# A change to a kernel

A Trainium2 kernel in raw Bass. Each change is traced through the code before it is run; then its result is given, and at the end why.

## The inputs

From the reference program:

~~~python
D_MODEL = 1024
BATCH = 1
SEQ = 256
DEPTH = 2
GRID_W = 64
N_MIXERS = 4
GROUP_WIDTH = D_MODEL // N_MIXERS
HEAD_DIM = 64
Q_BLOCK = 128
EPS = 1e-6
NA_HEADS = GROUP_WIDTH // HEAD_DIM
NA_WIN_ROWS = 8
NA_WIN_COLS = 16
DIFF_HEADS = GROUP_WIDTH // HEAD_DIM
DIFF_QK_DIM = HEAD_DIM // 2
DIFF_V_DIM = HEAD_DIM
GQA_HEADS = GROUP_WIDTH // HEAD_DIM
GQA_KV_HEADS = GQA_HEADS // 2
ROPE_THETA = 10000.0
MLA_HEADS = GROUP_WIDTH // HEAD_DIM
MLA_Q_LORA = GROUP_WIDTH
MLA_KV_LORA = GROUP_WIDTH // 2
MLA_NOPE_DIM = HEAD_DIM
MLA_ROPE_DIM = HEAD_DIM // 2
MLA_V_DIM = HEAD_DIM
D_FF = -(-8 * D_MODEL // (3 * 256)) * 256
IN_SIZES = (
    NA_HEADS * HEAD_DIM, NA_HEADS * HEAD_DIM, NA_HEADS * HEAD_DIM,
    DIFF_HEADS * 2 * DIFF_QK_DIM, DIFF_HEADS * 2 * DIFF_QK_DIM, DIFF_HEADS * DIFF_V_DIM,
    GQA_HEADS * HEAD_DIM, GQA_KV_HEADS * HEAD_DIM, GQA_KV_HEADS * HEAD_DIM,
    MLA_Q_LORA, MLA_KV_LORA, MLA_ROPE_DIM,
)
IN_WIDTH = sum(IN_SIZES)
A_HEADS = 8
TOP_K = 2
def setup_inputs(seed=0):
    out = dict(first_inputs(seed))
    for name, value in second_inputs(seed + 1).items():
        if name != "x":
            out[name + "_2"] = value
    return out
def setup_inputs(seed=0):
    import zlib
    import numpy as np
    out = dict(_drawn_inputs(seed))
    spreads = {}
    factors = {'gqa_q_norm': 4.39,
     'gqa_k_norm': 4.736,
     'mla_q_norm': 3.702,
     'ev_ckv_gain_2': 8.0,
     'ev_sinks_2': 64.0,
     'od_pe_k_2': 22.618,
     'od_pe_v_2': 4.062}
    for name, (base, spread) in spreads.items():
        noise = np.random.default_rng([zlib.crc32(name.encode()), seed]).standard_normal(out[name].shape)
        drawn = base * np.exp(spread * noise) if base else spread * noise
        out[name] = jnp.asarray(drawn.astype(out[name].dtype))
    for name, factor in factors.items():
        out[name] = (out[name] * factor).astype(out[name].dtype)
    return out
~~~

## The kernel

This version passes the check below. Parts that the changes do not touch are left out, as marked.

~~~python
import math
from contextlib import ExitStack, contextmanager
import numpy as np
import concourse.bass as bass
from concourse import mybir
F32 = mybir.dt.float32
U32 = mybir.dt.uint32
I32 = mybir.dt.int32
ALU = mybir.AluOpType
ACT = mybir.ActivationFunctionType
AX = mybir.AxisListType.X
P = 128
D = 1024
S = 256
T = S // P
# ... lines 16 to 21 left out
EPS, LN_EPS = 1e-6, 1e-5
# ... lines 23 to 29 left out
D_EXP = 3584
EXPERTS = 8
# ... lines 32 to 38 left out
WIDE = 1792
QUARTER = WIDE // 4
ROWS_OF = WIDE // P
WIDE_SLOT = 2 * WIDE
WIDE_SLOTS = 9
BODY = 1
TILE = 32
TILES = (3, 2, 3, 2, 3, 2, 3, 2)
RANKED = (3, 0, 4, 1, 5, 2, 6)
CAPS = tuple(TILE * n for n in TILES)
MANY, FEW = max(CAPS), min(CAPS)
# ... lines 50 to 53 left out
NEAR = 2 * ROWS - 1
# ... lines 55 to 73 left out
    after = np.where(apart >= 0, f(0), f(NEG))
# ... lines 75 to 94 left out
        self.count, self.last = {}, None
        self.turn = None
        self.ring = {r: 0 for r in RINGS}
    def tick(self, sem, *keys, by=1):
        self.count[sem.name] = self.count.get(sem.name, 0) + by
        self.last = (sem, self.count[sem.name])
        self.mark(*keys)
        return sem, by
# ... lines 103 to 110 left out
    def of(self, key, before=False):
        known = self.book["known"].get(key)
        if known is None:
            assert self.book["first"] or key[0] == "done", key
            return self.landed, 16
        name, value, loop = known[0].name, known[1], known[2]
        sem = self.book["sems"][name]
        step = self.book["step"].get((loop, name), 0)
        if self.turn and self.turn[0] == loop:
            value = value - (step if before else 0)
            assert value > 0, key
            return sem, self.turn[1] * step + value
        return sem, value + step * (LOOP_TURNS - 1)
    def own(self):
        sem, value = self.last or (self.landed, 16)
        if self.turn:
            return sem, self.turn[1] * self.book["step"].get((self.turn[0], sem.name), 0) + value
        return sem, value
# ... lines 129 to 143 left out
        for sem, value in self.count.items():
# ... lines 145 to 148 left out
        self.last = (self.last[0], self.count[self.last[0].name])
# ... lines 150 to 152 left out
def plan(a):
    stages, blocks, biases, vectors = [], [], [], []
    def block(src, p, k, c):
        blocks.append((src, p, k, c))
        return len(blocks) - 1
# ... lines 158 to 160 left out
        for c0 in range(first, width, 512):
# ... lines 162 to 172 left out
    def across(c, at, scale=1.0):
# ... lines 174 to 196 left out
        for c0 in range(0, width, 512):
# ... lines 198 to 212 left out
    before = norm("pre", vec=a["pre_mix_norm"][0])
# ... lines 214 to 281 left out
        before = norm("rms2", vec=a["post_mix_norm"][l], vec2=a["pre_ffn_norm"][l])
# ... lines 283 to 322 left out
    for asked, c0, c1, scale in ((latents, 0, 512, 1.0), (windowed, EV_Q, EV_Q + 512, HD ** -0.5)):
# ... lines 324 to 351 left out
    before, _ = cross(0, layer_norm(0, 0, early=True))
    stage("ffn", groups=dense(a["ff_w_gate_2"][0], a["ff_w_up_2"][0], a["ff_w_down_2"][0], D_FF), loose=True,
          turn=("X", before))
    before = layer_norm(0, 2)
# ... lines 356 to 390 left out
    before, attended = cross(1, layer_norm(1, 0, early=True))
# ... lines 392 to 394 left out
    steps = [{"m": m, "s": s} for m in range(EXPERTS) for s in range(D_EXP // WIDE)]
    downs = {}
    def columns_in(q, key, name):
        m, s = steps[q]["m"], steps[q]["s"]
        steps[q][key] = [block((name, m, slice(k, k + 2), slice(WIDE * s, WIDE * s + WIDE)), P, 2, WIDE)
# ... lines 400 to 412 stand in the diff
    groups = [ffn(a["moe_w_gate_2"][0, u // 2], a["moe_w_up_2"][0, u // 2], a["moe_w_down_2"][0, u // 2], D_EXP)
# ... lines 414 to 417 left out
    for kind, args in stages:
        if kind == "attend":
# ... lines 420 to 427 left out
            for m in range(len(args["preps"])):
                first = min(n for n, u in enumerate(units) if m in u["needs"])
                args["prep_at"].setdefault(args["preps"][m].get("at", max(first - 2, -1)), []).append(m)
    return stages, blocks, biases, vectors
def build(nc, a, out, book, cut=None):
    stages, blocks, biases, vectors = plan(a)
    if cut is not None:
        stages = stages[:cut] + [("store_x", {})]
# ... lines 436 to 439 left out
    memory_read = max([s["blocks"][0][0] for _, s in stages if s.get("lhs") == "memT"], default=None)
# ... lines 441 to 447 stand in the diff
        used_blocks |= {s[k] for k in ("uk", "uv") if k in s} | {b for k in ("w1", "w2") for b in s.get(k, ())}
    blocks = blocks[:max(used_blocks | {-1}) + 1]
# ... lines 450 to 452 left out
    with ExitStack() as ctx:
        def sb(name, shape, dt=F32):
            return ctx.enter_context(nc.sbuf_tensor(name, shape, dt))
# ... lines 456 to 458 left out
        def sem(name):
            book["sems"][name] = ctx.enter_context(nc.semaphore(name))
            return book["sems"][name]
        a_full, a_free, d_full, d_free, s_full, s_free, x_full, x_free = (
            sem(n) for n in ("a_full", "a_free", "d_full", "d_free", "s_full", "s_free", "x_full", "x_free"))
        filled = {"a": a_full, "d": d_full, "s": s_full, "x": x_full}
# ... lines 465 to 474 left out
        table_loaded, table_stored, line_stored, stored = (
            sem(n) for n in ("table_loaded", "table_stored", "line_stored", "stored"))
# ... lines 477 to 483 stand in the diff
        X = sb("X", [P, T, D])
        N = sb("N", [P, T, D])
# ... lines 486 to 491 left out
        O = sb("O", [P, T, D])
        PR = [sb("PR", [P, 2, T, S]), late[:, 6656:7680].rearrange("p (j t s) -> p j t s", j=2, t=T)]
# ... lines 494 to 496 left out
        ident = sb("ident", [P, P])
# ... lines 498 to 503 left out
        stat = sb("stat", [P, 64])
# ... lines 505 to 519 left out
        give = flat[:, 3200:3712].rearrange("p (b s) -> p b s", b=2)
        y_e = flat[:, 3712:4736]
        xg = hT[:, :, :].rearrange("p k s -> p (k s)").rearrange("p (b k s) -> p b k s", b=2, k=KD)
        slot_row = flat[:, 4736:4864]
        xs = [buf[:, 0:KD * SIDE].rearrange("p (k s) -> p k s", k=KD) for buf in (
            hT[:, :, :].rearrange("p k s -> p (k s)"), N[:, :, :].rearrange("p t c -> p (t c)"))]
        pick2 = flat[:, 2048:2048 + T * SIDE].rearrange("p (t s) -> p t s", t=T)
# ... lines 527 to 533 stand in the diff
        chosen = small[:, 32:48].rearrange("p (t e) -> p t e", t=T)
        load_f = small[:, 48:56]
# ... lines 536 to 541 left out
        earlier, every = QK[:, 0, 0, :], QK[:, 0, 1, :]
# ... lines 543 to 546 left out
        single, both, lower_sum, upper_sum = (PTf[:, 512 * i:512 * i + 512] for i in range(4))
# ... lines 548 to 581 left out
        KT = QK.rearrange("p a k n -> p (a k n)")[:, 0:512].rearrange("p (v g n) -> p v g n", v=2, g=2)
# ... lines 583 to 595 left out
        for n, (kind, args) in enumerate(stages):
# ... lines 597 to 606 left out
        for m, home in enumerate(bias_home):
# ... lines 608 to 629 left out
        def slot_view(n):
            _, p, k, c = blocks[n]
            i = slot_at(n)
            wide = first_slot <= n < past_slots
            home = room_of[:, WIDE_SLOT * i:WIDE_SLOT * (i + 1)] if wide else slots[:, i]
            return home[0:p, 0:k * c].rearrange("p (k c) -> p k c", k=k)
# ... lines 636 to 646 left out
        QI = NF[:, 0:1024]
        QT = QK.rearrange("p a k n -> p (a k n)")
# ... lines 649 to 655 stand in the diff
        def scattered_at(q):
            return [m for m in range(EXPERTS - 1) if turns_of_expert * (m + 1) + 1 == q]
        def gathered_at(q):
            return [g for g in range(1, EXPERTS // 2 + 1) if turns_of_expert * (2 * g - 1) - 1 == q]
        def ended_at(q):
            return q > 0 and q % turns_of_expert == 0
        def side(m):
            return (m + 1) // 2
        def sides(g):
            return [m for m in (2 * g - 1, 2 * g) if 0 <= m < EXPERTS]
        def columns_of(m):
            return slice(FEW, SIDE) if TILES[m] == 3 else slice(0, FEW)
# ... lines 668 to 680 left out
        block = ctx.enter_context(nc.Block())
        def bank(lane, r):
            n = lane.ring[r]
            lane.ring[r] += 1
            return ps[r, n % RINGS[r]], n
        def emptied(lane, r, n):
            return lane.back(("free", r), n - RINGS[r])
# ... lines 688 to 692 left out
        def _(sp):
# ... lines 694 to 710 left out
            for n in range(1, expert_stages[0]["first"] if expert_stages else len(blocks)):
                src = blocks[n][0]
                if isinstance(src, tuple):
                    name, m, ks, cs = src
                    if m and m not in expert_of:
                        sp.wait_ge(*lane.of(("ranked",)))
                        expert_of[m] = sp.value_load(loads[0:1, m - 1:m], min_val=1, max_val=EXPERTS - 1)
# ... lines 718 to 724 stand in the diff
                    sp.wait_ge(*lane.of(("lines",)))
                    for v, h0 in ((0, 0), (1, 8)):
                        sp.dma_start(line_d[v, h0:16, :, 0:384], lines[h0:16, v, 0:384].unsqueeze(1).broadcast_to(
                            [16 - h0, P, 384])).then_inc(*lane.tick(line_stored, ("line_stored",), by=16))
                if first_slot + WIDE_SLOTS <= n:
                    sp.wait_ge(*lane.of(("used", n - WIDE_SLOTS)))
# ... lines 731 to 755 left out
            for s in expert_stages:
                for n in range(s["first"] - WIDE_SLOTS, s["first"]):
                    sp.wait_ge(*lane.of(("used", n)))
                sp.wait_ge(*lane.of(("loads", 0)))
                start = dict(lane.count)
                n = sp.value_load(over, min_val=0, max_val=S)
                with sp.If(n > 0):
# ... lines 763 to 779 stand in the diff
            with nc.allow_non_contiguous_dma(reason="small tables"):
                pool.dma_start(ident[:, :], a["c_ident"]).then_inc(*lane.tick(ident_landed, ("ident",), by=16))
# ... lines 782 to 902 left out
        def _(pe):
            lane = Lane(book, "tensor", x_landed[0])
            state = {"group": 0, "pair": 0, "pass": 0, "e_group": 0}
            def slot(n):
                pe.wait_ge(*lane.of(("weights", n)))
                return slot_view(n)
# ... lines 909 to 1061 left out
                def values(u):
                    unit = units[u]
                    g, dv = unit["group"], unit["dv"]
                    if unit["first"]:
                        value_bank[stage_n, g] = bank(lane, "x")
                        pe.wait_ge(*emptied(lane, "x", value_bank[stage_n, g][1]))
                    b, n = value_bank[stage_n, g]
                    for j, job in enumerate(unit["jobs"]):
                        pe.wait_ge(*lane.of(("pt", stage_n, u, j)))
                        name, c = job["v"]
                        for t in range(T):
                            o = (t * groups[g]["slots"] + job["slot"]) * dv
                            kcs = [kc for kc, tt in turns(unit) if tt == t]
                            for kc in kcs:
                                last = pe.matmul(b[:, o:o + dv], PT[:, u % 2, j, turned_at[kc, t], :],
                                                 named[name][:, kc, c:c + dv], start=(kc == kcs[0]),
                                                 stop=(kc == kcs[-1]))
                    last.then_inc(*lane.tick(x_full, ("values", stage_n, u), *([("full", "x", n)] if unit["last"] else [])))
# ... lines 1080 to 1360 left out
            def gather(g):
                pe.wait_ge(*lane.of(("picked", g)))
                cut, parts = gather_cuts(g)
# ... lines 1364 to 1372 left out
            def turn_weights(g):
                pe.wait_ge(*lane.of(("weighed", g)))
# ... lines 1375 to 1383 stand in the diff
                pe.wait_ge(*lane.of(("y_e", m)))
                misc_bank["scatter", m] = [bank(lane, "s") for _ in range(2 * T)]
# ... lines 1386 to 1397 stand in the diff
                banks = wide_bank[w, q] = [(r, *bank(lane, r)) for r in rings[0:tiles]]
                for j, block_n in enumerate(steps_of[q][w]):
                    v = slot(block_n)
                    for k in (2 * j, 2 * j + 1):
                        for c, (r, b, n) in enumerate(banks):
                            if k == 0:
                                pe.wait_ge(*emptied(lane, r, n))
                            for i in range(4):
                                last = pe.matmul(b[TILE * i:TILE * i + TILE, 0:QUARTER], x[:, k, TILE * c:TILE * c + TILE],
                                                 v[:, k % 2, QUARTER * i:QUARTER * i + QUARTER], start=(k == 0),
                                                 stop=(k == KD - 1))
                            read = [("used", block_n)] if k % 2 and c == tiles - 1 else []
                            if k == KD - 1:
                                last.then_inc(*lane.tick(filled[r], ("full", r, n), *read))
                            elif read:
                                last.then_inc(*lane.tick(down_done, *read))
            def wide_down(q, downs):
# ... lines 1415 to 1421 left out
                products = []
                if TILES[m] == 3:
                    for row in range(0, ROWS_OF, 2):
                        for o in range(2):
                            products += [(0, j, c, row + o, half) for j, (c, half) in enumerate(((0, 0), (1, 0), (2, 0), (2, 1)))]
                        products += [(1, j, c, row + o, 1) for j, (c, o) in enumerate(((0, 0), (1, 0), (0, 1), (1, 1)))]
# ... lines 1428 to 1446 stand in the diff
                    elif read:
                        last.then_inc(*lane.tick(down_done, *read))
            def first_slots(steps, downs):
                for q in range(len(steps)):
# ... lines 1451 to 1453 left out
                    for done in scattered_at(q):
                        scatter(done)
                    for g in gathered_at(q):
# ... lines 1457 to 1467 stand in the diff
                state["pass"] += 1
# ... lines 1469 to 1528 left out
            for n, (kind, s) in enumerate(stages):
# ... lines 1530 to 1574 left out
                    first_slots(s["steps"], s["downs"])
                elif kind == "experts":
# ... lines 1577 to 1582 stand in the diff
                    with pe.Else():
                        pe.wait_ge(*before)
# ... lines 1585 to 1590 left out
        def _(act):
            lane = Lane(book, "scalar", x_landed[0])
            state = {"pair": 0, "root": 0, "pass": 0, "e_group": 0}
            def root():
                r = state["root"]
                state["root"] += 1
                act.wait_ge(*lane.of(("variance", r)))
                w = book["width"].get(r, 1)
                act.activation(stat[:, 0:w], stat[:, 0:w], ACT.Sqrt).then_inc(*lane.tick(act_order, ("root", r)))
# ... lines 1600 to 1743 left out
            def gathered(g):
                cut, parts = gather_cuts(g)
                w = cut.stop - cut.start
                for ks, (b, n) in zip(parts, misc_bank["gather", g]):
                    act.wait_ge(*lane.of(("full", "a", n)))
                    act.activation(xs[g % 2][:, ks[0]:ks[-1] + 1, cut], b[:, 0:len(ks) * w].rearrange(
                        "p (k s) -> p k s", k=len(ks)), ACT.Copy).then_inc(
                        *lane.tick(a_free, ("free", "a", n), *[("xg", m) for m in sides(g)]))
            def weights_turned(g):
                b, n = misc_bank["turn", g]
                act.wait_ge(*lane.of(("full", "a", n)))
# ... lines 1755 to 1768 stand in the diff
                    return
                b, n = bank(lane, "x")
                act.wait_ge(*lane.of(("full", "x", n)))
                if m >= 2:
                    act.wait_ge(*lane.of(("summed", m - 2)))
                act.activation(upper, b[64:P, :], ACT.Copy).then_inc(*lane.tick(act_order, ("upper", m)))
            def first_slots(steps, downs):
                for q in range(len(steps)):
# ... lines 1777 to 1783 left out
                        gathered(g)
                    for g in [0] if q == 0 else gathered_at(q):
# ... lines 1786 to 1793 stand in the diff
                state["pass"] += 1
                for k0 in (0, 4):
                    b, n = bank(lane, "a")
                    act.wait_ge(*lane.of(("full", "a", n)))
                    act.activation(xg[:, m % 2, k0:k0 + 4, :].rearrange("p k s -> p (k s)"), b[:, :], ACT.Copy).then_inc(
# ... lines 1799 to 1816 left out
            for n, (kind, s) in enumerate(stages):
# ... lines 1818 to 1835 left out
                elif kind == "norm":
# ... lines 1837 to 1844 stand in the diff
                elif kind == "ffn":
                    ffn(s, n)
                elif kind == "index_scores":
# ... lines 1848 to 1851 left out
                    act.activation(QT[0:HD, 0:S], b[0:HD, 0:S], ACT.Copy).then_inc(*lane.tick(act_order))
# ... lines 1853 to 1925 left out
                elif kind == "experts":
                    start, before = dict(lane.count), lane.own()
                    with act.If(state["tokens"] > 0):
# ... lines 1929 to 1934 stand in the diff
                            act.sem_inc(sem, count)
                leave(lane, n)
        @block.vector
        def _(dve):
            lane = Lane(book, "vector", x_landed[0])
            state = {"pair": 0, "root": 0, "group": 0, "pass": 0, "e_group": 0}
            def do(ins, *keys, sem=dve_order):
                ins.then_inc(*lane.tick(sem, *keys))
                dve.wait_ge(*lane.own())
            def post(ins, *keys, sem=dve_order):
                ins.then_inc(*lane.tick(sem, *keys))
            def start_root(width, source, scale, eps):
                r = state["root"]
                state["root"] += 1
                book["width"][r] = width
                do(dve.tensor_scalar(stat[:, 0:width], source, scale, eps, ALU.mult, ALU.add), ("variance", r))
                return r
            def end_root(width, r):
                dve.wait_ge(*lane.of(("root", r)))
                do(dve.reciprocal(stat[:, 0:width], stat[:, 0:width]))
# ... lines 1955 to 1960 left out
            def use_vec(m):
                dve.wait_ge(*lane.of(("vec", m)))
                return vec[:, m % VEC_SLOTS, :]
# ... lines 1964 to 1980 left out
                                do(dve.tensor_tensor(part, part, b[:, :], ALU.add), ("free", r, n), sem=emptying[r])
# ... lines 1982 to 1989 left out
                                 *([] if joint else [("free", r, n)]), ("vec_used", s["vec"]), sem=emptying[r])
# ... lines 1991 to 1997 left out
                           ("vec_used", m), tile)
# ... lines 1999 to 2003 left out
                                                        ALU.add), ("free", r, n), sem=emptying[r])
# ... lines 2005 to 2007 left out
                        do(dve.scalar_tensor_tensor(x, x, mu, g, ALU.subtract, ALU.mult), ("vec_used", s["gain"]))
                        end_root(1, r)
                        do(dve.scalar_tensor_tensor(x, x, stat[:, 0:1], shift, ALU.mult, ALU.add),
                           ("vec_used", s["shift"]), tile)
            def last_norm(s):
                g, shift = use_vec(s["gain"]), use_vec(s["shift"])
                dve.wait_ge(*lane.own())
                r = start_root(T, stat[:, 33:36:2], 1.0, LN_EPS)
                for t in range(T):
                    for c in (0, 512):
                        o, x = O[:, t, c:c + 512], X[:, t, c:c + 512]
                        post(dve.scalar_tensor_tensor(x, o, stat[:, 32 + 2 * t:33 + 2 * t], g[:, c:c + 512],
                                                      ALU.subtract, ALU.mult), ("vec_used", s["gain"]))
                    if t == 0:
                        end_root(T, r)
                    dve.wait_ge(*lane.own())
                    for c in (0, 512):
# ... lines 2025 to 2030 stand in the diff
                do(dve.bn_aggr(stat[:, 32 + 2 * t:34 + 2 * t], stat[:, 36:48]))
# ... lines 2032 to 2093 left out
            def attend(s, stage_n, head=False):
# ... lines 2095 to 2097 left out
                def maxima(u):
                    unit = units[u]
                    for j, job in enumerate(unit["jobs"]):
# ... lines 2101 to 2108 left out
                        if job.get("selected"):
                            for t in range(T):
                                keys = seen(unit, t)
                                ins = dve.tensor_tensor(tile[:, t, 0:keys], tile[:, t, 0:keys], score[:, t, 0:keys],
# ... lines 2113 to 2131 left out
                def normed(g):
# ... lines 2133 to 2155 left out
                           ("free", "x", n), sem=x_free)
# ... lines 2157 to 2162 left out
                    for at, (s0, k, name, c) in enumerate(group["out"]):
                        o = named[name][:, :, c:c + k * dv].rearrange("p t (s c) -> p t s c", c=dv)
                        ins = dve.tensor_tensor(o, got[:, :, s0:s0 + k, :],
# ... lines 2166 to 2212 left out
                do(dve.tensor_tensor(cmp_sc, b[:, 0:480], cmp_bias, ALU.add), ("free", "d", n), sem=d_free)
# ... lines 2214 to 2235 left out
                        post(dve.tensor_copy(O[:, t, 512 * c:512 * c + 512], b[:, :]), ("free", r, n), sem=x_free)
# ... lines 2237 to 2271 left out
                do(dve.tensor_copy(x, b[:, 0:2 * w]), ("free", "d", n), sem=d_free)
# ... lines 2273 to 2291 left out
                                           ALU.add), ("free", "d", n), sem=d_free)
# ... lines 2293 to 2299 left out
                                         pairs.unsqueeze(2).broadcast_to(heads), ALU.mult), ("free", "d", n), sem=d_free)
# ... lines 2301 to 2320 left out
                       *([("free", "d", n)] if t else []), sem=d_free)
# ... lines 2322 to 2330 left out
                do(dve.tensor_copy(load_f, b[:, 0:8]), ("free", "d", n), sem=d_free)
# ... lines 2332 to 2377 left out
            def place_of(t, m):
                return placed_at[:, t, m - 1:m] if m else place[:, t, 0:1]
            def gate_of(t, m):
                return gate_at[:, t, m - 1:m] if m else gate_t[:, t, 0:1]
# ... lines 2382 to 2387 left out
            def weights(g):
                if g:
# ... lines 2390 to 2397 stand in the diff
                b, n = bank(lane, "x")
                dve.wait_ge(*lane.of(("full", "x", n)))
                if m == EXPERTS - 1:
                    post(dve.tensor_copy(y_e[0:FEW, 0:512], b[0:FEW, :]), ("free", "x", n), ("y_e", m), sem=x_free)
                    return
                if TILES[m] < 3:
                    post(dve.tensor_copy(y_e[0:FEW, 0:512], b[0:FEW, :]), sem=x_free)
                    post(dve.tensor_copy(y_e[0:FEW, 512:1024], b[FEW:P, :]), ("free", "x", n), ("y_e", m), sem=x_free)
                    return
                post(dve.tensor_copy(y_e[0:MANY, 0:512], b[0:MANY, :]), sem=x_free)
                post(dve.tensor_copy(y_e[64:MANY, 512:1024], b[MANY:P, :]), ("free", "x", n), sem=x_free)
                b, n = bank(lane, "x")
                dve.wait_ge(*lane.of(("upper", m)))
                dve.wait_ge(*lane.of(("full", "x", n)))
                post(dve.tensor_tensor(y_e[0:64, 512:1024], upper, b[0:64, :], ALU.add), ("free", "x", n), ("y_e", m),
                     ("summed", m), sem=x_free)
            def gather_out(m):
                for t in range(T):
                    for half in range(2):
                        b, n = misc_bank["scatter", m][2 * t + half]
# ... lines 2418 to 2427 stand in the diff
                        picks(g)
# ... lines 2429 to 2436 stand in the diff
                        post(dve.tensor_tensor(gated[:, c, :], gated[:, c, :], b[:, 0:QUARTER], ALU.mult), ("free", r, n),
# ... lines 2438 to 2440 left out
                    dve.wait_ge(*lane.own())
                    tiles = TILES[steps[q]["m"]]
                    for i, turned in enumerate(turned_of(q)):
                        for c in range(tiles):
# ... lines 2445 to 2452 stand in the diff
                state["pass"] += 1
                dve.wait_ge(*lane.back(("gathered",), m - 2))
                dve.wait_ge(*lane.back(("weigh_turned",), m - 2))
                for t in range(T):
                    at = place[:, t, bass.ds(e, 1)]
# ... lines 2458 to 2509 left out
                                     first[:, P:3 * P].rearrange("p (m s) -> p m s", m=2), ALU.add), ("free", r, n), sem=joined)
# ... lines 2511 to 2515 left out
                do(dve.tensor_tensor(c[:, 1, 0], u[:, 1], m[:, 3], ALU.add), ("free", r, n), ("joined", w, p), sem=joined)
# ... lines 2517 to 2528 left out
                do(dve.tensor_tensor(t4, b21, t2, ALU.subtract), ("down_summed", group["down"]), sem=down_summed)
# ... lines 2530 to 2534 left out
                do(dve.tensor_tensor(both, single, m6[:, :], ALU.add), ("free", r6, n6), sem=alone)
                do(dve.tensor_tensor(lower_sum, both, m7[:, :], ALU.add), ("free", r7, n7), sem=alone)
                post(dve.tensor_tensor(upper_sum, both, m5[:, :], ALU.add), sem=alone)
                do(dve.tensor_tensor(corner, lower_sum, m5[:, :], ALU.add), ("free", r5, n5), sem=alone)
# ... lines 2539 to 2562 left out
                        dve.tensor_tensor(target, silu[p % 2], whole["up"], ALU.mult).then_inc(
                            *lane.tick(dve_order, ("hidden", p)))
# ... lines 2565 to 2575 left out
            for n, (kind, s) in enumerate(stages):
# ... lines 2577 to 2581 left out
                if kind == "lines":
                    b, m = bank(lane, "d")
                    dve.wait_ge(*lane.of(("full", "d", m)))
                    for v in range(2):
                        do(dve.tensor_tensor(lines[:, v, :], b[0:16, :], line_mask[:, v, :], ALU.add),
# ... lines 2587 to 2594 stand in the diff
                    head_norms(s)
                elif kind == "mla_keys":
# ... lines 2597 to 2640 left out
                elif kind == "ffn":
                    ffn(s["groups"], n)
# ... lines 2643 to 2654 stand in the diff
                            dve.sem_inc(sem, count)
                leave(lane, n)
# ... lines 2657 to 2668 left out
    for _ in range(2):
# ... lines 2670 to 2677 left out
~~~

## The check

Each version is built for the chip and then run in the instruction-level simulator with its race detector on. The run must end, and the outputs must be finite and agree with the reference within bounds. A version can fail by a data race, a semaphore race, a deadlock, NaN or inf, wrong values, a read of memory that it has not written, or a refusal by the build. The simulator fills memory that was never written with NaN and refuses most reads of bytes that still belong to an earlier tile.

## Change 1, to the kernel above

~~~diff
--- before.py
+++ after.py
@@ -400,13 +400,15 @@
                          for k in range(0, KD, 2)]
     def lower(q):
         m, s = steps[q]["m"], steps[q]["s"]
-        downs[q] = [block(("moe_w_down_2", m, s, j), P, 1, WIDE_SLOT) for j in range(4)]
+        cuts = [0, 7, 14, 21, 28] if q < len(steps) - 1 else [0, 7, 14, 21, 26, 28]
+        downs[q] = [(c0, c1, block(("moe_w_down_2", m, s, slice(512 * c0, 512 * c1)), P, 1, 512 * (c1 - c0)))
+                    for c0, c1 in zip(cuts, cuts[1:])]
     first_slot = len(blocks)
     for q in range(len(steps)):
         columns_in(q, "gate", "moe_w_gate_2")
+        columns_in(q, "up", "moe_w_up_2")
         if q:
             lower(q - 1)
-        columns_in(q, "up", "moe_w_up_2")
     lower(len(steps) - 1)
     stage("first_slots", steps=steps, downs=downs, first=first_slot, loose=True)
     first = len(blocks)
@@ -441,7 +443,7 @@
     used_blocks = {b[0] for _, s in stages for b in s.get("blocks", []) if b[0] is not None}
     for _, s in stages:
         used_blocks |= {b for q in s.get("steps", []) for key in ("gate", "up") for b in q[key]}
-        used_blocks |= {b for down in s.get("downs", {}).values() for b in down}
+        used_blocks |= {b for down in s.get("downs", {}).values() for _, _, b in down}
         for g in s.get("groups", []):
             for x in (g if isinstance(g, list) else [g]):
                 used_blocks |= {x["gate"], x["up"], x["down"]}
@@ -477,7 +479,7 @@
         dve_order, act_order, pool_order, exped, maxed = (
             sem(n) for n in ("dve_order", "act_order", "pool_order", "exped", "maxed"))
         tokens_summed, weights_summed, joined = (sem(n) for n in ("tokens_summed", "weights_summed", "joined"))
-        down_summed, alone = sem("down_summed"), sem("alone")
+        down_summed, alone, normalised = sem("down_summed"), sem("alone"), sem("normalised")
         room_of = sb("slots", [P, (SLOTS + LATE) * SLOT])
         slots = room_of[:, 0:SLOTS * SLOT].rearrange("p (i c) -> p i c", i=SLOTS)
         late = room_of[:, SLOTS * SLOT:(SLOTS + LATE) * SLOT]
@@ -527,7 +529,7 @@
         weigh2 = flat[:, 2560:2560 + T * SIDE].rearrange("p (t s) -> p t s", t=T)
         upper = flat[0:64, 3200:3712]
         gated = flat[:, 0:3 * QUARTER].rearrange("p (c n) -> p c n", c=3)
-        gives = PR[0][0:MANY, :, :, :].rearrange("p a t s -> p (a t s)").rearrange("p (b e s) -> p b e s", b=2, e=2)
+        gives = PR[0][:, :, :, :].rearrange("p a t s -> p (a t s)").rearrange("p (b e s) -> p b e s", b=2, e=2)
         turned_room = [PT[:, :, :, :, :].rearrange("p a j k n -> p (a j k n)")[:, 672 * i:672 * i + 672] for i in range(3)]
         turned_room.append(flat[:, 3 * QUARTER:3 * QUARTER + 672])
         place = small[:, 16:32].rearrange("p (t e) -> p t e", t=T)
@@ -649,7 +651,8 @@
         turns_of_expert = D_EXP // WIDE
         steps_of = [s for kind, s in stages if kind == "first_slots"][0]["steps"]
         sums_bank = {}
-        wide_bank, misc_bank = {}, {}
+        wide_bank, misc_bank, final_bank = {}, {}, {}
+        last_stage = [s for kind, s in stages if kind == "last_norm"][0]
         def turned_of(q):
             tiles = TILES[q // turns_of_expert]
             return [turned_room[2 * (q % 2) + i][:, 0:7 * TILE * tiles].rearrange("p (b s) -> p b s", b=7) for i in range(2)]
@@ -718,7 +721,7 @@
                     w = a[name][0, bass.ds(expert_of[m], 1)] if m else a[name][0, 0:1]
                     if name == "moe_w_down_2":
                         src = w.rearrange("e (s p k) c -> p (e s) (k c)", p=P, k=ROWS_OF)[
-                            :, ks:ks + 1, WIDE_SLOT * cs:WIDE_SLOT * cs + WIDE_SLOT]
+                            :, ks:ks + 1, cs]
                     else:
                         src = w.rearrange("e (k p) c -> p (e k) c", p=P)[:, ks, cs]
                 if n == second_ffn:
@@ -763,17 +766,20 @@
                     with lane.loop(sp, 2) as e:
                         for groups in s["groups"]:
                             expert(e, groups)
+                    for t in range(T):
+                        for c in (0, 512):
+                            sp.wait_ge(*lane.of(("last", t, c)))
+                            sp.dma_start(out[0, t * P:(t + 1) * P, c:c + 512], X[:, t, c:c + 512]).then_inc(stored, 16)
                 with sp.Else():
                     added = {sem.name: count for sem, count in lane.since(start)}
                     for i in range(SLOTS):
                         sp.wait_ge(*lane.of(("weights", first_slot - SLOTS + (i - first_slot) % SLOTS)))
                         sp.sem_inc(slot_landed[i], added[slot_landed[i].name])
-            for t in range(T):
-                for c in (0, 512):
-                    sp.wait_ge(*lane.of(("last", t, c)))
-                    sp.dma_start(out[0, t * P:(t + 1) * P, c:c + 512], X[:, t, c:c + 512]).then_inc(
-                        *lane.tick(stored, ("stored",), by=16))
-            sp.wait_ge(*lane.own())
+                    for t in range(T):
+                        for c in (0, 512):
+                            sp.wait_ge(*lane.of(("normalised", t, c)))
+                            sp.dma_start(out[0, t * P:(t + 1) * P, c:c + 512], N[:, t, c:c + 512]).then_inc(stored, 16)
+            sp.wait_ge(stored, 2 * T * 16)
         @block.gpsimd
         def _(pool):
             lane = Lane(book, "gpsimd", x_landed[0])
@@ -1375,9 +1381,9 @@
                 b, n = misc_bank["turn", g] = bank(lane, "a")
                 pe.wait_ge(*emptied(lane, "a", n))
                 for i, m in enumerate(sides(g)):
+                    rows, cut = (P, slice(0, P)) if m == EXPERTS - 1 else (CAPS[m], columns_of(m))
                     for t in range(T):
-                        last = pe.transpose(b[0:CAPS[m], (i * T + t) * P:(i * T + t + 1) * P],
-                                            weigh2[:, t, columns_of(m)], ident[:, :])
+                        last = pe.transpose(b[0:rows, (i * T + t) * P:(i * T + t + 1) * P], weigh2[:, t, cut], ident[:, :])
                 last.then_inc(*lane.tick(a_full, ("full", "a", n), *[("weigh_turned", m) for m in sides(g)]))
             def scatter(m):
                 pe.wait_ge(*lane.of(("give", m)))
@@ -1386,12 +1392,26 @@
                 for t in range(T):
                     for half in range(2):
                         b, n = misc_bank["scatter", m][2 * t + half]
-                        if m == EXPERTS - 1 and half:
-                            pe.wait_ge(*lane.of(("y_half", m)))
                         pe.wait_ge(*emptied(lane, "s", n))
                         pe.matmul(b[:, :], gives[0:CAPS[m], side(m) % 2, m % 2, t * P:(t + 1) * P],
                                   y_e[0:CAPS[m], 512 * half:512 * half + 512], start=True, stop=True).then_inc(
                             *lane.tick(s_full, ("full", "s", n), ("given", m)))
+            def begin_sums():
+                pe.wait_ge(*lane.of(("added", EXPERTS - 2)))
+                for t, r in enumerate("sd"):
+                    final_bank[t] = [(r, *bank(lane, r)) for _ in range(2)]
+                    for half, (r, b, n) in enumerate(final_bank[t]):
+                        pe.wait_ge(*emptied(lane, r, n))
+                        pe.matmul(b[:, :], ident[:, :], O[:, t, 512 * half:512 * half + 512], start=True, stop=False)
+            def scatter_last():
+                m = EXPERTS - 1
+                pe.wait_ge(*lane.of(("give", m)))
+                for t in range(T):
+                    for half, (r, b, n) in enumerate(final_bank[t]):
+                        pe.wait_ge(*lane.of(("y_half" if half else "y_e", m)))
+                        rows = slice(FEW * half, FEW * half + FEW)
+                        pe.matmul(b[:, :], gives[rows, side(m) % 2, m % 2, t * P:(t + 1) * P], y_e[rows, 0:512],
+                                  start=False, stop=True).then_inc(*lane.tick(filled[r], ("full", r, n), ("given", m)))
             def wide_columns(q, w, rings):
                 m, tiles = steps_of[q]["m"], TILES[steps_of[q]["m"]]
                 x = xs[side(m) % 2][:, :, columns_of(m)]
@@ -1428,19 +1448,20 @@
                 else:
                     for row in range(ROWS_OF):
                         products += [(0, j, c, row, half) for j, (c, half) in enumerate(((0, 0), (1, 0), (0, 1), (1, 1)))]
-                home = [(2 * row + half) // 7 for _, _, _, row, half in products]
+                home = [[c0 <= 2 * row + half < c1 for c0, c1, _ in downs[q]].index(True) for _, _, _, row, half in products]
                 finals = {max(i for i, p in enumerate(products) if p[0] == a): a for a in range(TILES[m] - 1)}
                 for i, (a, j, c, row, half) in enumerate(products):
                     b, n = sums_bank[m][a]
+                    c0, _, block_n = downs[q][home[i]]
                     if home[i] not in home[:i]:
-                        slot(downs[q][home[i]])
-                    at = 512 * ((2 * row + half) % 7)
+                        slot(block_n)
+                    at = 512 * (2 * row + half - c0)
                     before = [p for p in products[:i] if p[0:2] == (a, j)]
                     behind = [p for p in products[i + 1:] if p[0:2] == (a, j)]
                     last = pe.matmul(b[TILE * j:TILE * j + TILE, :], turned[row // 7][:, row % 7, TILE * c:TILE * c + TILE],
-                                     slot_view(downs[q][home[i]])[:, 0, at:at + 512], start=(s == 0 and not before),
+                                     slot_view(block_n)[:, 0, at:at + 512], start=(s == 0 and not before),
                                      stop=(s == turns_of_expert - 1 and not behind))
-                    read = [] if home[i] in home[i + 1:] else [("used", downs[q][home[i]])]
+                    read = [] if home[i] in home[i + 1:] else [("used", block_n)]
                     read += [("wide_down", q)] if i == len(products) - 1 else []
                     if s == turns_of_expert - 1 and i in finals:
                         last.then_inc(*lane.tick(x_full, ("full", "x", n), *read))
@@ -1457,11 +1478,12 @@
                         gather(g)
                     for g in [0] if q == 0 else gathered_at(q):
                         turn_weights(g)
+                    wide_columns(q, "up", "aas")
                     if q:
                         wide_down(q - 1, downs)
-                    wide_columns(q, "up", "aas")
+                begin_sums()
                 wide_down(len(steps) - 1, downs)
-                scatter(EXPERTS - 1)
+                scatter_last()
                 state["pass"], state["e_group"] = EXPERTS, 0
             def expert(groups):
                 m = state["pass"]
@@ -1577,6 +1599,7 @@
                     start, before = dict(lane.count), lane.own()
                     tokens = pe.value_load(over, min_val=0, max_val=S)
                     with pe.If(tokens > 0):
+                        pe.wait_ge(*lane.of(("outcome", T - 1, 1)))
                         with lane.loop(pe, 2) as e:
                             for groups in s["groups"]:
                                 expert(groups)
@@ -1755,14 +1778,15 @@
                 for i, m in enumerate(sides(g)):
                     if m >= 4:
                         act.wait_ge(*lane.of(("given", m - 4)))
-                    act.activation(gives[0:CAPS[m], g % 2, m % 2, :], b[0:CAPS[m], i * S:i * S + S], ACT.Copy).then_inc(
+                    rows = P if m == EXPERTS - 1 else CAPS[m]
+                    act.activation(gives[0:rows, g % 2, m % 2, :], b[0:rows, i * S:i * S + S], ACT.Copy).then_inc(
                         *lane.tick(a_free, ("free", "a", n), ("give", m)))
             def outcome(m):
                 b, n = bank(lane, "x")
                 if m == EXPERTS - 1:
                     act.wait_ge(*lane.of(("given", m - 1)))
                     act.wait_ge(*lane.of(("full", "x", n)))
-                    act.activation(y_e[0:FEW, 512:1024], b[FEW:P, :], ACT.Copy).then_inc(
+                    act.activation(y_e[FEW:P, 0:512], b[FEW:P, :], ACT.Copy).then_inc(
                         *lane.tick(act_order, ("y_half", m)))
                     return
                 if TILES[m] < 3:
@@ -1786,8 +1810,15 @@
                         weights_turned(g)
                     if ended_at(q):
                         outcome(q // turns_of_expert - 1)
+                act.activation(stat[:, 63:64], ident[:, 0:1], ACT.Sqrt).then_inc(*lane.tick(act_order))
                 outcome(EXPERTS - 1)
-                act.activation(stat[:, 63:64], ident[:, 0:1], ACT.Sqrt).then_inc(*lane.tick(act_order))
+                for t in range(T):
+                    root()
+                for t in range(T):
+                    for half, (r, b, n) in enumerate(final_bank[t]):
+                        act.wait_ge(*lane.of(("lowered", t, half)))
+                        act.activation(O[:, t, 512 * half:512 * half + 512], b[:, :], ACT.Copy).then_inc(
+                            *lane.tick(a_free, ("free", r, n), ("outcome", t, half)))
                 state["pass"], state["e_group"] = EXPERTS, 0
             def expert(groups):
                 m = state["pass"]
@@ -1837,8 +1868,6 @@
                     for _ in range(T if s["early"] else 1):
                         norm_roots(s)
                 elif kind == "latent_norm":
-                    root()
-                elif kind == "last_norm":
                     root()
                 elif kind == "head_norms":
                     root()
@@ -1929,6 +1958,7 @@
                         with lane.loop(act, 2) as e:
                             for groups in s["groups"]:
                                 expert(groups)
+                        root()
                     with act.Else():
                         act.wait_ge(*before)
                         for sem, count in lane.since(start):
@@ -2025,6 +2055,22 @@
                         x = X[:, t, c:c + 512]
                         post(dve.scalar_tensor_tensor(x, x, stat[:, t:t + 1], shift[:, c:c + 512], ALU.mult, ALU.add),
                              ("vec_used", s["shift"]), ("last", t, c))
+            def last_tile(s, t):
+                g, shift = use_vec(s["gain"]), use_vec(s["shift"])
+                halves = [(half, slice(512 * half, 512 * half + 512), *final_bank[t][half]) for half in range(2)]
+                for half, c, r, b, n in halves:
+                    dve.wait_ge(*lane.of(("full", r, n)))
+                    do(dve.bn_stats(stat[:, 36 + 6 * half:42 + 6 * half], b[:, :]))
+                do(dve.bn_aggr(stat[:, 32:34], stat[:, 36:48]))
+                root_n = start_root(1, stat[:, 33:34], 1.0, LN_EPS)
+                for half, c, r, b, n in halves:
+                    post(dve.scalar_tensor_tensor(N[:, t, c], b[:, :], stat[:, 32:33], g[:, c], ALU.subtract, ALU.mult),
+                         ("lowered", t, half), ("vec_used", s["gain"]))
+                end_root(1, root_n)
+                for half, c, r, b, n in halves:
+                    post(dve.scalar_tensor_tensor(N[:, t, c], N[:, t, c], stat[:, 0:1], shift[:, c], ALU.mult, ALU.add),
+                         ("vec_used", s["shift"]), ("normalised", t, c.start), sem=normalised)
+                dve.wait_ge(*lane.own())
             def moments(t):
                 for c in range(2):
                     do(dve.bn_stats(stat[:, 36 + 6 * c:42 + 6 * c], O[:, t, 512 * c:512 * c + 512]))
@@ -2390,8 +2436,9 @@
                     dve.wait_ge(*lane.of(("weigh_turned", sides(g - 1)[-1])))
                 for m in sides(g):
                     for t in range(T):
-                        post(dve.tensor_scalar(weigh2[:, t, columns_of(m)], slot_row[:, 0:CAPS[m]], place_of(t, m),
-                                               gate_of(t, m), ALU.is_equal, ALU.mult), ("weighed", g))
+                        for first in (0, FEW) if m == EXPERTS - 1 else (columns_of(m).start,):
+                            post(dve.tensor_scalar(weigh2[:, t, first:first + CAPS[m]], slot_row[:, 0:CAPS[m]],
+                                                   place_of(t, m), gate_of(t, m), ALU.is_equal, ALU.mult), ("weighed", g))
             def outcome(m):
                 if m:
                     dve.wait_ge(*lane.of(("given", m - 1)))
@@ -2418,10 +2465,7 @@
                         dve.wait_ge(*lane.of(("full", "s", n)))
                         y = O[:, t, 512 * half:512 * half + 512]
                         dve.tensor_tensor(y, y, b[:, :], ALU.add).then_inc(
-                            *lane.tick(s_free, ("free", "s", n)))
-                    if m == EXPERTS - 1:
-                        dve.wait_ge(*lane.own())
-                        moments(t)
+                            *lane.tick(s_free, ("free", "s", n), ("added", m)))
             def first_slots(steps, downs):
                 for q in range(len(steps)):
                     for g in gathered_at(q):
@@ -2429,8 +2473,6 @@
                         weights(g)
                     for m in scattered_at(q):
                         gather_out(m)
-                    if ended_at(q):
-                        outcome(q // turns_of_expert - 1)
                     dve.wait_ge(*lane.of(("gate_silu", q)))
                     for c, (r, b, n) in enumerate(wide_bank["up", q]):
                         dve.wait_ge(*lane.of(("full", r, n)))
@@ -2445,8 +2487,11 @@
                             post(dve.transpose(turned[:, :, TILE * c:TILE * c + TILE],
                                                gated[:, c, :].rearrange("p (i b) -> p b i", b=ROWS_OF)[:, 7 * i:7 * i + 7, :]),
                                  ("wide_turned", q), sem=wide_freed)
+                    if ended_at(q):
+                        outcome(q // turns_of_expert - 1)
                 outcome(EXPERTS - 1)
-                gather_out(EXPERTS - 1)
+                for t in range(T):
+                    last_tile(last_stage, t)
                 state["pass"], state["e_group"] = EXPERTS, 0
             def expert(groups, start, e):
                 m = state["pass"]
@@ -2587,8 +2632,6 @@
                            ("lines",), ("free", "d", m), sem=d_free)
                 elif kind == "norm":
                     norm(s, n)
-                elif kind == "last_norm":
-                    last_norm(s)
                 elif kind == "first_slots":
                     first_slots(s["steps"], s["downs"])
                 elif kind == "head_norms":
@@ -2643,12 +2686,14 @@
                 elif kind == "experts":
                     start, before = dict(lane.count), lane.own()
                     with dve.If(state["tokens"] > 0):
+                        dve.wait_ge(*lane.of(("outcome", T - 1, 1)))
                         with lane.loop(dve, 2) as e:
                             for first, groups in zip(s["starts"], s["groups"]):
                                 expert(groups, first, e)
                         dve.wait_ge(*lane.own())
                         for t in range(T):
                             moments(t)
+                        last_norm(last_stage)
                     with dve.Else():
                         dve.wait_ge(*before)
                         for sem, count in lane.since(start):
~~~

### Trace

1. Hunks in order.
- `lower`: down blocks become `(c0, c1, block)` with cuts in units of 512; the last step gets five blocks; `up` is planned before `lower(q - 1)`.
- `used_blocks` unpacks the triples. New semaphore `normalised`. `gives` spans 128 partitions. New `final_bank`, `last_stage`.
- SP: source slice `cs`; the stores move into `If` (from `X`) and `Else` (from `N`), ending in `wait_ge(stored, 64)`.
- PE: `turn_weights` uses 128 rows for m=7; new `begin_sums`, `scatter_last` on rings "s" and "d"; `wide_down` gets `home` and `at` from the cuts; "up" precedes `wide_down`; the `If` waits on `("outcome", 1, 1)`.
- ACT: `gives` rows, `y_e[FEW:P, 0:512]`, two `root()`, copies of the final banks to `O`; the last `root()` moves into the `If`.
- DVE: `last_tile`, doubled `weigh2` for m=7, key `("added", m)`, `outcome` moved behind the transposes, `last_norm` moved into the `If`.

2. Down blocks. ROWS_OF=14, so `2*row+half` runs 0..27. The cuts 0,7,14,21,28 give 7×512=3584=WIDE_SLOT. The last step has 21..26 (2560) and 26..28 (1024). For row 13, half 1, the index is 27, c0=26, `at`=512, inside 1024. The source row holds 14×1024=14336=28×512 elements. Shapes agree.

3. Slot order. Block n waits for `("used", n - 9)`. The plan order gate(q), up(q), down(q-1) is now also PE's order of use, so block n-9 is always consumed before PE asks for n. No cycle arises here.

4. Can the moved `outcome` deadlock? There are 16 steps, `turns_of_expert`=2. At q=2 PE runs gate(2), up(2), `wide_down(1)`, which raises `("full","x")` for m=0. DVE runs the multiply, the transposes of q=2, then `outcome(0)`, so it now follows the step that fills the bank. `outcome(0)` waits on nothing from q=3. `scatter(0)` is at q=3 and waits for `("y_e", 0)`, which DVE reaches within q=2. `outcome(1)` at q=4 waits `("given", 0)` from q=3, already issued. Where ACT runs its gate activation relative to its own `outcome` is in left-out lines.

5. Turned rooms. DVE at q writes the rooms of parity q%2, last read by `wide_down(q-2)` in PE step q-1. DVE waits for the full of up(q), a later matmul; the Trainium skill (PSUM — Partial Sum Buffer) states matmuls complete in program order. That covers the overwrite.

6. Doubled weights for m=7. CAPS[7]=64=FEW, side(7)=4, sides(4)=[7]. `weigh2[:, t, 0:64]` and `[64:128]` are both written, SIDE=160 holds them. PE transposes 128 columns into `b[0:128, t*128...]`; ACT copies 128 rows into `gives[:, 0, 1, :]` after `("given", 3)`. In `scatter_last` half 1 reads `gives[64:128]` and `y_e[64:128, 0:512]`, both starting at partition 64, written by ACT under `y_half`. ACT's write follows `("given", 6)`; DVE writes partitions 0:64 only.

7. Row tiles. `scatter_last` half 0 uses rows 0:64, half 1 rows 64:128, into different banks. Each bank earlier took a full 128-row identity matmul with `start=True`; `wide_down(15)` between them writes "x" banks only, so the written-bits survive and the accumulate is sound.

8. `begin_sums` reads `O` after `("added", 6)`; scatter(6) is at q=15, and the key carries the last `gather_out(6)` add on `s_free`. Do its "s" banks exist free? up(15) has 2 tiles, rings "aa", so the previous "s" users are scatter(6), freed by those same adds. The previous "d" users are gate banks, awaited by `emptied`. The ring sizes are left out.

9. PSUM readers. In `last_tile(t)` DVE reads each bank in `bn_stats` and in the `lowered` instruction; ACT's copy waits for `("lowered", t, half)`, and DVE reads that bank no more. ACT runs both roots before the copies: root for t=1 waits for its variance, which DVE reaches after `end_root` of t=0, with no dependence on a copy. The pairing of root numbers matches, two in `first_slots`, one in the `If`.

10. `stat` across tiles. The two `lowered` posts read `stat[:, 32:33]`, are followed by `end_root`, whose `do` waits on a later `dve_order` count, so the `normalised` instructions read finished `N`. `dve.wait_ge(*lane.own())` on `normalised` closes tile 0 before tile 1 rewrites `stat[:, 0:1]` and `stat[:, 32:34]`. ACT's dummy Sqrt touches column 63 only.

11. `N` aliases `xs[1]`, last read by expert 6 (side 3) at q=13; DVE writes `N` after a full of `scatter_last`, later on PE. ACT's write of `O` follows `lowered`, which follows full, which follows the `begin_sums` read.

12. Which semaphore do the new ACT copies increment? All four tick `a_free` under keys `("free", r, n)` with r "s" or "d". Keys map to (semaphore, value) through `book["known"]`, and `tick` counts per lane, so this is consistent as long as only ACT increments `a_free`; the printed `a_free` ticks are all ACT's. `("outcome", 1, 1)` is the last of the four.

13. Ring counters. `emptied` uses `lane.back(("free", r), n - RINGS[r])`, whose body is left out. PE takes two more "d" banks and two "s" banks in place of four. DVE and ACT read these from `final_bank`, as with `misc_bank`, without advancing `lane.ring`. In the overflow `expert`, ACT and DVE call `bank(lane, ...)` on their own counters; whether `leave` or `loop` realigns them is left out, and `wide_bank` already shares PE's allocation in the same way.

14. Else branches. `before = lane.own()` is now a `normalised` value on DVE and an `a_free` value on ACT; each engine waits for it, then adds `lane.since(start)`. DVE's catch-up now includes the `dve_order` ticks of `last_norm`, ACT's the extra root on `act_order`. Is an outside waiter met by these bulk increments? SP's `Else` waits on the separate `normalised`, values 1..4, untouched by the `If`. SP's `("last", t, c)` waits sit only in the `If`. ACT's waits on `lowered` are on `dve_order`, and DVE's bulk increment comes after those values are truly reached. DVE's last root wait is passed only after the real root tick, while ACT's bulk increment follows its final copy.

15. Stores. Either branch issues four DMAs of 16 on `stored`, and the only wait is for the full 64. The `X` stores in the `If` follow `last`.

16. Weighing. No printed line shows an unordered access, a cycle or an illegal operand. The riskiest new access is ACT's read of the final banks beside DVE's, closed by `act.wait_ge(*lane.of(("lowered", t, half)))`; next is the `begin_sums` read of `O`, closed by `("added", EXPERTS - 2)`. Residual risk lies in the left-out ring bookkeeping and the ACT order inside `first_slots`. The version is expected to pass.

Verdict before the run: it passes the check (chance of passing: 66 in 100).

### Result

The version passed the check. It also gave the right result on a Trainium2 chip.

## Why change 1 passed

A near version failed with a data race:

~~~text
PsumBankConflict: PSUM bank conflict (core 0): Activation READ(ps_x1) and the earlier DVE READ(ps_x1) both use PSUM bank 7, partitions 0-31, and nothing orders them: the earlier instruction is DVE instruction #1750 and engine Activation is only synchronized with DVE instructions through #1749.
Prior Instruction I-17903 : DVE TensorCopy wait:S[x_full]>=82 out=[dt.float32@proj_set+3712:[[4928, 128], [1, 256]]] in=[dt.float32@ps_x1_set:[[512, 128], [1, 256]]]  update:S[x_free]++1
[cut]
~~~

From that version to this one:

~~~diff
--- before.py
+++ after.py
@@ -1407,8 +1407,7 @@
                 m = EXPERTS - 1
                 pe.wait_ge(*lane.of(("give", m)))
-                pe.wait_ge(*lane.of(("y_e", m)))
-                pe.wait_ge(*lane.of(("y_half", m)))
                 for t in range(T):
                     for half, (r, b, n) in enumerate(final_bank[t]):
+                        pe.wait_ge(*lane.of(("y_half" if half else "y_e", m)))
                         rows = slice(FEW * half, FEW * half + FEW)
                         pe.matmul(b[:, :], gives[rows, side(m) % 2, m % 2, t * P:(t + 1) * P], y_e[rows, 0:512],
@@ -1788,5 +1787,5 @@
                     act.wait_ge(*lane.of(("given", m - 1)))
                     act.wait_ge(*lane.of(("full", "x", n)))
-                    act.activation(y_e[:, S:2 * S], b[:, S:2 * S], ACT.Copy).then_inc(
+                    act.activation(y_e[FEW:P, 0:512], b[FEW:P, :], ACT.Copy).then_inc(
                         *lane.tick(act_order, ("y_half", m)))
                     return
@@ -2447,5 +2446,5 @@
                 dve.wait_ge(*lane.of(("full", "x", n)))
                 if m == EXPERTS - 1:
-                    post(dve.tensor_copy(y_e[:, 0:S], b[:, 0:S]), ("free", "x", n), ("y_e", m), sem=x_free)
+                    post(dve.tensor_copy(y_e[0:FEW, 0:512], b[0:FEW, :]), ("free", "x", n), ("y_e", m), sem=x_free)
                     return
                 if TILES[m] < 3:
~~~

The tightest place is the last expert's "x" bank. In `outcome(EXPERTS - 1)`, DVE and ACT both wait for `("given", m - 1)` and `("full", "x", n)` and then read that bank with nothing ordering them against each other. DVE's `("free", "x", n)` does not cover ACT.

The partition split keeps this right. With `FEW` = 32×2 = 64, DVE reads `b[0:FEW, :]`, partitions 0-63, and ACT reads `b[FEW:P, :]`, partitions 64-127. The Trainium skill (PSUM — Partial Sum Buffer) states that two engines collide on one bank × 32-partition quadrant, reads against reads and disjoint columns included. It also states that different quadrants of one bank run clean. DVE holds quadrants 0 and 1, and ACT holds 2 and 3. The pair was already split this way before the change, which moved only ACT's destination to `y_e[FEW:P, 0:512]`.

The near version split by columns over all 128 partitions. I-17903, a 128-partition, 256-column copy out of `ps_x1` that updates `x_free`, matches `tensor_copy(y_e[:, 0:S], b[:, 0:S])`. The Activation read is likely `b[:, S:2 * S]`. The message reports bank 7, partitions 0-31, unordered, which agrees with the skill's rule. No chip run of the near version is shown; this version's chip run gave the right result.

The trace in hindsight. The pass was forecast without tracing the tightest pair, ACT's `b[FEW:P, :]` beside DVE's `b[0:FEW, :]`. Step 6 checked only the `y_e` destinations; step 16 ranked the final banks riskiest, rightly closed by `("lowered", t, half)` in step 9.

Step 13 is right at "PE takes two more "d" banks": the DVE and ACT lines do not take them, but `begin_sums` does, two "s" and two "d" against four "s", so that count holds. 

Steps 4, 8 and 13 rested on left-out lines, and step 6's "SIDE=160" was inferred (64+96), not printed. The pass settles the ring bookkeeping and ACT's order for this input; whether it took `If` or `Else` is not shown.

To carry over. When one PSUM bank is emptied by DVE and ACT behind the same "full" wait, check that their reads lie in different 32-partition quadrants or that one waits for the other. A split by columns inside a quadrant still collides.
